# Hybrid delta-rule and differential-attention transformer block with squared-ReLU MLP

A Trainium2 kernel in Tile, and a series of changes to it. Each change is traced through the code, then its result is given.

The kernel normalises 512 rows of width 2048, turns them feature-major on the tensor engine, and splits the operands of its large projections into `hi` and `lo` parts whose three products add up in PSUM. Eight delta-rule heads run in pairs through `delta_proj` and `delta_scan`, four differential-attention heads follow, and all head outputs go through the DRAM tiles `yscr` into the `w_o` projection. The MLP handles `w_up` and `w_down` in 16 blocks of 512 features; 15 of the down projections use seven products in place of eight, and generators interleave up and down steps. Most weights stream through the tags `raw`, `hi` and `lo`; scratch tiles share the two slots of tag `m`. The framework derives all semaphores from tile accesses, and a tile gives up its slot after its last accessor.

## The inputs

The reference program's inputs, by name, type and shape:

~~~text
x: float32 [1, 512, 2048]
attn_norm: float32 [1, 2048]
w_in: float32 [1, 2048, 7184]
conv_w: float32 [1, 4, 3072]
a_log: float32 [1, 8]
dt_bias: float32 [1, 8]
dn_norm: float32 [1, 128]
lambda_q1: float32 [1, 128]
lambda_k1: float32 [1, 128]
lambda_q2: float32 [1, 128]
lambda_k2: float32 [1, 128]
df_norm: float32 [1, 256]
rel_bias: float32 [32, 4]
w_o: float32 [1, 2048, 2048]
mlp_norm: float32 [1, 2048]
w_up: float32 [1, 2048, 8192]
w_down: float32 [1, 8192, 2048]
final_norm: float32 [2048]
~~~

## The kernel

This version passes the check below.

~~~python
import math
from contextlib import ExitStack, nullcontext
import numpy as np
import concourse.bass as bass
import concourse.tile as tile
from concourse import mybir
from concourse._compat import with_exitstack
from concourse.masks import make_identity
F32 = mybir.dt.float32
F32R = mybir.dt.float32r
AF = mybir.ActivationFunctionType
ALU = mybir.AluOpType
AX = mybir.AxisListType.X
P = 128
S = 512
NT = S // P
D = 2048
KD = D // P
NH = 8
NF = 4
DFF = 8192
NB = 32
NEG = -1.0e30
@with_exitstack
def hybrid_block(ctx: ExitStack, tc: tile.TileContext, x, attn_norm, w_in, conv_w, a_log, dt_bias,
                 dn_norm, lq1, lk1, lq2, lk2, df_norm, rel_bias, w_o, mlp_norm, w_up, w_down,
                 final_norm, onehot, out):
    nc = tc.nc
    V, A, G, T = nc.vector, nc.scalar, nc.gpsimd, nc.tensor
    cp = ctx.enter_context(tc.tile_pool(name="cp", bufs=1))
    mp = ctx.enter_context(tc.tile_pool(name="mp", bufs=1))
    bp = ctx.enter_context(tc.tile_pool(name="bp", bufs=1))
    dp = ctx.enter_context(tc.tile_pool(name="dp", bufs=1, space=bass.MemoryType.DRAM))
    ps = ctx.enter_context(tc.tile_pool(name="ps", bufs=1, space=bass.MemoryType.PSUM))
    BUFS = {"p": 11, "w": 9, "m": 2, "u": 16, "raw": 6, "hi": 3, "lo": 3}
    uid = [0]
    def big(tag, shape, dt=F32, nm=None):
        uid[0] += 1
        return bp.tile(shape, dt, tag=tag, bufs=BUFS[tag], name=f"{nm or tag}_{uid[0]}")
    def small(n, nm="sm", dt=F32):
        uid[0] += 1
        return mp.tile([P, n], dt, tag=f"small{n}", bufs=8, name=f"{nm}_{uid[0]}")
    def acc():
        uid[0] += 1
        return ps.tile([P, 512], F32, tag="acc", bufs=4, name=f"acc_{uid[0]}")
    def bank():
        uid[0] += 1
        return ps.tile([P, 512], F32, tag="s", bufs=4, name=f"s_{uid[0]}")
    sps = bank
    def flat(t):
        return t.rearrange("p c s -> p (c s)")
    def quad(t):
        return t.rearrange("p (c s) -> p c s", c=NT)
    xt = []
    for t in range(NT):
        row = []
        for i in range(2):
            z = big("p", [P, 2, 512], nm="x")
            (nc.sync if i else A).dma_start(out=flat(z), in_=x[0, t * P:(t + 1) * P, i * 1024:(i + 1) * 1024])
            row += [z[:, 0, :], z[:, 1, :]]
        xt.append(row)
    ident = cp.tile([P, P], F32, name="ident")
    make_identity(nc, ident)
    ones = cp.tile([P, P], F32, name="ones")
    G.memset(ones, 1.0)
    upper = cp.tile([P, P], F32, name="upper")
    G.affine_select(upper, ones, [[1, P]], ALU.is_ge, 0.0, base=0, channel_multiplier=-1)
    slow = cp.tile([P, P], F32, name="slow")
    G.affine_select(slow, ones, [[-1, P]], ALU.is_gt, 0.0, base=0, channel_multiplier=1)
    flip = cp.tile([P, P], F32, name="flip")
    G.affine_select(flip, ones, [[1, P]], ALU.is_equal, 0.0, base=-(P - 1), channel_multiplier=1)
    mhalf = cp.tile([P, 16], F32, name="mhalf")
    G.memset(mhalf, -0.5)
    vrow = cp.tile([39, P], F32, name="vrow")
    for a, n, src in ((0, 16, attn_norm), (16, 16, mlp_norm), (32, 1, dn_norm), (33, 2, df_norm),
                      (35, 1, lq1), (36, 1, lk1), (37, 1, lq2), (38, 1, lk2)):
        A.dma_start(out=vrow[a:a + n, :], in_=src.rearrange("o (k p) -> (o k) p", p=P))
    crow = cp.tile([96, P], F32, name="crow")
    A.dma_start(out=crow, in_=conv_w[0].rearrange("j (k p) -> (j k) p", p=P))
    pv = sps()
    T.transpose(pv[:, 0:39], vrow, ident[:39, :39])
    vec = cp.tile([P, 39], F32, name="vec")
    V.tensor_copy(vec, pv[:, 0:39])
    pc = sps()
    T.transpose(pc[:, 0:96], crow, ident[:96, :96])
    cw = cp.tile([P, 96], F32, name="cw")
    V.tensor_scalar(cw, pc[:, 0:96], 0.5, None, op0=ALU.mult)
    g_attn, g_mlp, g_dn = vec[:, 0:16], vec[:, 16:32], vec[:, 32:33]
    g_df = cp.tile([P, 2], F32, name="g_df")
    lam_init = 0.8 - 0.6 * math.exp(-0.3 * 0)
    V.tensor_scalar(g_df, vec[:, 33:35], 1.0 - lam_init, None, op0=ALU.mult)
    alb = cp.tile([P, 16], F32, name="alb")
    A.dma_start(out=alb[:, 0:8], in_=bass.AP(a_log.tensor, a_log.offset, [[0, P], [1, 8]]))
    A.dma_start(out=alb[:, 8:16], in_=bass.AP(dt_bias.tensor, dt_bias.offset, [[0, P], [1, 8]]))
    ea = cp.tile([P, 8], F32, name="ea")
    A.activation(ea, alb[:, 0:8], AF.Exp)
    lp = cp.tile([P, 2], F32, name="lp")
    V.tensor_mul(lp[:, 0:1], vec[:, 35:36], vec[:, 36:37])
    V.tensor_mul(lp[:, 1:2], vec[:, 37:38], vec[:, 38:39])
    plam = sps()
    T.matmul(plam[:, 0:2], lhsT=ones, rhs=lp, start=True, stop=True)
    le = cp.tile([P, 2], F32, name="le")
    A.activation(le, plam[:, 0:2], AF.Exp)
    lam = cp.tile([P, 1], F32, name="lam")
    V.scalar_tensor_tensor(lam, le[:, 0:1], lam_init, le[:, 1:2], op0=ALU.add, op1=ALU.subtract)
    rb = cp.tile([P, NF], F32, name="rb")
    G.memset(rb, 0.0)
    G.memset(rb[32:33, :], NEG)
    A.dma_start(out=rb[0:NB, :], in_=rel_bias)
    oh = big("m", [P, 383], nm="oh")
    A.dma_start(out=oh, in_=onehot)
    prb = sps()
    T.matmul(prb[:NF, :383], lhsT=rb, rhs=oh, start=True, stop=True)
    rrow = big("m", [NF, 383], nm="rrow")
    V.tensor_copy(rrow, prb[:NF, :383])
    rscr = dp.tile([NF, 383], F32, name="rscr")
    A.dma_start(out=rscr, in_=rrow)
    def rsqrt(dst, src, n, scale, eps):
        t = small(n, "rs")
        G.tensor_scalar(t, src, scale, eps, op0=ALU.mult, op1=ALU.add)
        G.tensor_tensor(dst, t, mhalf[:, 0:n], op=ALU.pow)
    def load_w(src, shape, chain=True):
        raw = big("raw", [P, int(np.prod(shape[1:]))])
        with tc.issue_after(last_load[0].ins) if last_load[0] else nullcontext():
            d = nc.sync.dma_start(out=raw.rearrange("p (k n) -> p k n", k=shape[1]), in_=src)
        if chain:
            last_load[0] = d
        return raw
    last_load = [None]
    def parts(raw, k, tags=("hi", "lo")):
        n = raw.shape[1]
        hi, lo = (big(t, [P, n], F32R) for t in tags)
        A.activation(hi, raw, AF.Copy)
        V.tensor_sub(lo, raw, hi.bitcast(F32))
        return tuple(z.rearrange("p (k n) -> p k n", k=k) for z in (hi, lo))
    def split(src, shape, tags=("hi", "lo")):
        return parts(load_w(src, shape), shape[1], tags)
    def split_rows(psrc, scale):
        u = big("u", [P, 2, 512], F32R)
        hi, lo = u[:, 0, :], u[:, 1, :]
        if scale is None:
            A.activation(hi, psrc, AF.Copy)
            V.tensor_sub(lo, psrc, hi.bitcast(F32))
        else:
            A.activation(hi, psrc, AF.Identity, scale=scale)
            V.scalar_tensor_tensor(lo, psrc, scale, hi.bitcast(F32), op0=ALU.mult, op1=ALU.subtract)
        return hi, lo
    def to_feature_major(rows, rstd, scales):
        r = []
        for q in range(4):
            rq = []
            for t in range(NT):
                if t % 2 == 0:
                    z = big("w", [P, 2, 512], nm="un")
                V.tensor_scalar(z[:, t % 2, :], rows[t][q], rstd[t], None, op0=ALU.mult)
                rq.append(z[:, t % 2, :])
            for k in range(4 * q, 4 * q + 4):
                pt = bank()
                for t in range(NT):
                    T.transpose(pt[:, t * P:(t + 1) * P], rq[t][:, (k % 4) * P:(k % 4 + 1) * P], ident)
                r.append(split_rows(pt, scales[:, k:k + 1]))
        return r
    def sumsq(src, col, on_act):
        junk = big("m", [P, 512], nm="junk")
        if on_act:
            A.activation(junk, src, AF.Square, accum_out=col)
        else:
            V.scalar_tensor_tensor(junk, src, 1.0, src, op0=ALU.mult, op1=ALU.mult, accum_out=col)
    def rms_col(ss, eps):
        tot = small(1, "tot")
        V.tensor_reduce(tot, ss, axis=AX, op=ALU.add)
        rs = small(1, "rstd")
        rsqrt(rs, tot, 1, 1.0 / D, eps)
        return rs
    def rms_rows(rows, eps, on_act=(True, True, True, True)):
        r = []
        for t in range(NT):
            ss = small(4, "ss")
            for q in range(4):
                sumsq(rows[t][q], ss[:, q:q + 1], on_act[q])
            r.append(rms_col(ss, eps))
        return r
    def cols_steps(po, w, col, act):
        for u in range(2):
            hi, lo = split(w[u * 1024:(u + 1) * 1024, col:col + P].rearrange("(k p) n -> p k n", p=P), [P, 8, P])
            for j in range(8):
                k = u * 8 + j
                ah, al = act[k]
                T.matmul(po, lhsT=hi[:, j, :], rhs=ah, start=k == 0, stop=False)
                T.matmul(po, lhsT=hi[:, j, :], rhs=al, start=False, stop=False)
                T.matmul(po, lhsT=lo[:, j, :], rhs=ah, start=False, stop=k == KD - 1)
            yield
    def gemm_cols(w, col, act):
        po = acc()
        for _ in cols_steps(po, w, col, act):
            pass
        return po
    def gemm_rows(w, row0, nk, col, n, act, banks=acc):
        po = [banks() for _ in range(NT)]
        per = max(j for j in range(1, 1024 // n + 1) if nk % j == 0)
        for u in range(nk // per):
            r0 = row0 + u * per * P
            if callable(act):
                act(u * per)
            hi, lo = split(w[r0:r0 + per * P, col:col + n].rearrange("(k p) n -> p k n", p=P), [P, per, n])
            for j in range(per):
                k = u * per + j
                ah, al = act(k) if callable(act) else act[k]
                for t in range(NT):
                    o = po[t][:, 0:n]
                    st = slice(t * P, (t + 1) * P)
                    T.matmul(o, lhsT=ah[:, st], rhs=hi[:, j, :], start=k == 0, stop=False)
                    T.matmul(o, lhsT=ah[:, st], rhs=lo[:, j, :], start=False, stop=False)
                    T.matmul(o, lhsT=al[:, st], rhs=hi[:, j, :], start=False, stop=k == nk - 1)
        return po
    uT = to_feature_major(xt, rms_rows(xt, 1e-6, (True, False, True, False)), g_attn)
    W = w_in[0]
    C_Z, C_DQ, C_DK, C_DV = 3072, 4112, 5136, 6160
    sz = [big("w", [P, 2, NT, P], nm="sz") for _ in range(4)]
    ab = cp.tile([P, NT, 16], F32, name="ab")
    for lo_h, nh in ((0, 3), (3, 3), (6, 2)):
        n = nh * P + (16 if lo_h == 6 else 0)
        po = gemm_rows(W, 0, KD, C_Z + lo_h * P, n, uT, bank if lo_h == 3 else acc)
        for t in range(NT):
            th = big("w", [P, nh * P], nm="th")
            A.activation(th, po[t][:, 0:nh * P], AF.Tanh, scale=0.5)
            for i in range(nh):
                hd = lo_h + i
                V.scalar_tensor_tensor(sz[hd // 2][:, hd % 2, t, :], th[:, i * P:(i + 1) * P], 1.0,
                                       po[t][:, i * P:(i + 1) * P], op0=ALU.add, op1=ALU.mult)
            if lo_h == 6:
                V.tensor_copy(ab[:, t, :], po[t][:, nh * P:nh * P + 16])
    NS = NH * NT
    beta = cp.tile([P, NH, NT], F32, name="beta")
    gg = cp.tile([P, NH, NT], F32, name="gg")
    bv = ab[:, :, 0:8].rearrange("p t h -> p h t")
    av = ab[:, :, 8:16].rearrange("p t h -> p h t")
    def s32(nm):
        uid[0] += 1
        return mp.tile([P, NH, NT], F32, tag="s32", bufs=6, name=f"{nm}_{uid[0]}")
    e1 = s32("e1")
    A.activation(e1, bv, AF.Exp, scale=-1.0)
    V.tensor_scalar(e1, e1, 1.0, None, op0=ALU.add)
    V.reciprocal(beta, e1)
    xa = s32("xa")
    V.tensor_tensor(xa, av, alb[:, 8:16].unsqueeze(2).to_broadcast([P, NH, NT]), op=ALU.add)
    ex = s32("ex")
    A.activation(ex, xa, AF.Abs)
    A.activation(ex, ex, AF.Exp, scale=-1.0)
    dd = s32("dd")
    V.tensor_scalar(dd, ex, 2.0, None, op0=ALU.add)
    V.reciprocal(dd, dd)
    V.tensor_mul(ex, ex, dd)
    s2 = s32("s2")
    V.tensor_mul(s2, ex, ex)
    V.tensor_scalar(dd, s2, 1.0 / 17, 1.0 / 15, op0=ALU.mult, op1=ALU.add)
    for c in (13, 11, 9, 7, 5, 3, 1):
        V.tensor_mul(dd, dd, s2)
        V.tensor_scalar(dd, dd, 1.0 / c, None, op0=ALU.add)
    V.scalar_tensor_tensor(dd, ex, 2.0, dd, op0=ALU.mult, op1=ALU.mult)
    V.tensor_scalar(xa, xa, 0.0, None, op0=ALU.max)
    V.tensor_add(dd, dd, xa)
    V.scalar_tensor_tensor(gg, dd, -1.0, ea.unsqueeze(2).to_broadcast([P, NH, NT]), op0=ALU.mult, op1=ALU.mult)
    ggf = gg.rearrange("p h t -> p (h t)")
    dec = cp.tile([P, 3, NH, NT], F32, name="dec")
    for i, m in enumerate((upper, slow, ones)):
        pg = sps()
        T.matmul(pg[:, 0:NS], lhsT=m, rhs=ggf, start=True, stop=True)
        A.activation(dec[:, i].rearrange("p h t -> p (h t)"), pg[:, 0:NS], AF.Exp)
    def conv_silu(po, tile_i, dst):
        z = big("p", [P, 2, 512], nm="cv")
        c, th = z[:, 0, :], z[:, 1, :]
        A.activation(c, po, AF.Identity, scale=cw[:, 72 + tile_i:73 + tile_i])
        for sft in (1, 2, 3):
            j = 3 - sft
            V.scalar_tensor_tensor(c[:, sft:], po[:, 0:512 - sft], cw[:, 24 * j + tile_i:24 * j + tile_i + 1],
                                   c[:, sft:], op0=ALU.mult, op1=ALU.add)
        A.activation(th, c, AF.Tanh)
        V.scalar_tensor_tensor(dst, quad(th), 1.0, quad(c), op0=ALU.add, op1=ALU.mult)
    def bc(col, n=P):
        return col.unsqueeze(2).to_broadcast([P, NT, n])
    def b4(nm):
        return big("p" if nm in ("kq", "vT", "dm", "pT") else "w", [P, 8, P], nm=nm)
    def delta_proj(b):
        heads = (2 * b, 2 * b + 1)
        h0 = heads[0]
        hs = slice(h0, h0 + 2)
        kq = []
        vT = b4("vT")
        for i, hd in enumerate(heads):
            t = b4("kq").rearrange("p (c a) s -> p c a s", a=2)
            conv_silu(gemm_cols(W, 1024 + hd * P, uT), 8 + hd, t[:, :, 0, :])
            conv_silu(gemm_cols(W, hd * P, uT), hd, t[:, :, 1, :])
            conv_silu(gemm_cols(W, 2048 + hd * P, uT), 16 + hd, vT[:, 4 * i:4 * i + 4, :])
            kq.append(t)
        idx = [(i, c, 4 * i + c) for i in range(2) for c in range(NT)]
        nrm = small(16, "nrm")
        dm, pT = b4("dm"), b4("pT")
        for i in range(2):
            pk, pq = sps(), sps()
            for c in range(NT):
                T.transpose(pk[:, c * P:(c + 1) * P], kq[i][:, c, 0, :], ident)
            for c in range(NT):
                T.transpose(pq[:, c * P:(c + 1) * P], kq[i][:, c, 1, :], ident)
            for a, pp in ((0, pk), (1, pq)):
                for c in range(NT):
                    n = 8 * a + 4 * i + c
                    A.activation(dm[:, c, :], pp[:, c * P:(c + 1) * P], AF.Square, accum_out=nrm[:, n:n + 1])
        rn = small(16, "rn")
        rsqrt(rn, nrm, 16, 1.0, 1e-6)
        kn, qn = rn[:, 0:8], rn[:, 8:16]
        bt = beta[:, hs, :].rearrange("p h t -> p (h t)")
        bkn, bkn2, nbe, qn1 = (small(8, n) for n in ("bkn", "bkn2", "nbe", "qn1"))
        V.tensor_mul(bkn, bt, kn)
        V.tensor_mul(bkn2, bkn, kn)
        V.scalar_tensor_tensor(nbe, bkn2, -1.0, dec[:, 0, hs, :].rearrange("p h t -> p (h t)"), op0=ALU.mult, op1=ALU.mult)
        V.tensor_scalar(qn1, qn, P ** -0.5, None, op0=ALU.mult)
        for i in range(2):
            pw = sps()
            for c in range(NT):
                T.transpose(pw[:, c * P:(c + 1) * P], vT[:, 4 * i + c, :], ident)
            V.tensor_tensor(vT[:, 4 * i:4 * i + 4, :], quad(pw), bc(bkn[:, 4 * i:4 * i + 4]), op=ALU.mult)
        V.tensor_tensor(dm, slow.unsqueeze(1).to_broadcast([P, 8, P]),
                        gg[:, hs, :].rearrange("p h t -> p (h t)").unsqueeze(2).to_broadcast([P, 8, P]), op=ALU.mult)
        for i in range(2):
            hf = slice(4 * i, 4 * i + 4)
            pd = sps()
            T.matmul(pd, lhsT=upper, rhs=flat(dm[:, hf, :]), start=True, stop=True)
            A.activation(flat(dm[:, hf, :]), pd, AF.Exp)
            pe = sps()
            for c in range(NT):
                T.transpose(pe[:, c * P:(c + 1) * P], dm[:, 4 * i + c, :], ident)
            A.activation(flat(pT[:, hf, :]), pe, AF.Copy)
        G.affine_select(dm, dm, [[0, 8], [-1, P]], ALU.is_gt, 0.0, base=0, channel_multiplier=1)
        G.affine_select(pT, pT, [[0, 8], [1, P]], ALU.is_ge, 0.0, base=0, channel_multiplier=-1)
        for i in range(2):
            for c2 in range(2):
                pq = sps()
                n = 4 * i + 2 * c2
                for e in range(2):
                    c = 2 * c2 + e
                    T.matmul(pq[:, e * 256:(e + 1) * 256], lhsT=kq[i][:, c, 0, :],
                             rhs=kq[i][:, c, :, :].rearrange("p a s -> p (a s)"), start=True, stop=True)
                    V.scalar_tensor_tensor(dm[:, n + e, :], pq[:, e * 256:e * 256 + P], bkn2[:, n + e:n + e + 1],
                                           dm[:, n + e, :], op0=ALU.mult, op1=ALU.mult)
                V.tensor_tensor(pT[:, n:n + 2, :], pq.rearrange("p (a b s) -> p a b s", a=2, b=2)[:, :, 1, :],
                                pT[:, n:n + 2, :], op=ALU.mult)
        mscr = dp.tile([8, 4, 32, 32], F32, name=f"mscr_{h0}")
        tscr = dp.tile([8, 4, 32, 32], F32, name=f"tscr_{h0}")
        for b in range(4):
            A.dma_start(out=mscr[:, b].rearrange("c r s -> r c s"), in_=dm[32 * b:32 * b + 32, :, 32 * b:32 * b + 32])
        L = big("m", [P, 1024], nm="L")
        for r in range(4):
            A.dma_start(out=L[32 * r:32 * r + 32, :], in_=mscr.rearrange("c b r s -> (c b) (r s)"))
        V.memset(L[:, 0:1024:33], -1.0)
        Lv = L.rearrange("p (r s) -> p r s", r=32)
        work = big("m", [P, 4, 256], nm="X")
        X = work[:, 0, :].rearrange("p (r s) -> p r s", r=8)
        G.memset(X, 0.0)
        for r in range(4):
            G.memset(X[32 * r:32 * r + 32].rearrange("p r s -> p (r s)")[:, 8 * r:8 * r + 232:33], 1.0)
        for c in range(30, -1, -1):
            n = 32 - c
            tmp = work[:, 1 + c % 2, 0:8 * n].rearrange("p (r s) -> p r s", r=8)
            V.tensor_tensor(tmp, X[:, :, c:32], Lv[:, c:32, c].unsqueeze(1).to_broadcast([P, 8, n]), op=ALU.mult)
            V.tensor_reduce(X[:, :, c:c + 1], tmp, axis=AX, op=ALU.add, negate=True)
        tw = tscr.rearrange("c b (q r) s -> q (c b) (r s)", q=4)
        for r in range(4):
            A.dma_start(out=tw[r], in_=X[32 * r:32 * r + 32].rearrange("p r s -> p (r s)"))
        return dict(heads=heads, kq=kq, vb=vT, dm=dm, pT=pT, tscr=tscr, nbe=nbe, qn=qn1)
    def delta_scan(heads, kq, vb, dm, pT, tscr, nbe, qn):
        t0 = b4("t0")
        G.memset(t0, 0.0)
        for b in range(4):
            A.dma_start(out=t0[32 * b:32 * b + 32, :, 32 * b:32 * b + 32], in_=tscr[:, b].rearrange("c r s -> r c s"))
        ut = b4("ut")
        for i in range(2):
            hf = slice(4 * i, 4 * i + 4)
            pu = sps()
            for c in range(NT):
                T.transpose(pu[:, c * P:(c + 1) * P], t0[:, 4 * i + c, :], ident)
            A.activation(flat(ut[:, hf, :]), pu, AF.Copy)
        R = b4("R")
        for i in range(2):
            hf = slice(4 * i, 4 * i + 4)
            pr = sps()
            for c in range(NT):
                T.matmul(pr[:, c * P:(c + 1) * P], lhsT=dm[:, 4 * i + c, :], rhs=ut[:, 4 * i + c, :], start=True, stop=True)
            A.activation(flat(R[:, hf, :]), pr, AF.Copy)
        for i in range(2):
            hf = slice(4 * i, 4 * i + 4)
            pr = sps()
            for c in range(NT):
                T.matmul(pr[:, c * P:(c + 1) * P], lhsT=t0[:, 4 * i + c, :], rhs=R[:, 4 * i + c, :], start=True, stop=True)
            for a in range(2):
                rw, cl = slice(64 * a, 64 * a + 32), slice(64 * a + 32, 64 * a + 64)
                A.activation(ut[rw, hf, cl], quad(pr)[rw, :, cl], AF.Copy, scale=-1.0)
        t1, R2 = t0, R
        for i in range(2):
            hf = slice(4 * i, 4 * i + 4)
            pt1 = sps()
            for c in range(NT):
                T.transpose(pt1[:, c * P:(c + 1) * P], ut[:, 4 * i + c, :], ident)
            A.activation(flat(t1[:, hf, :]), pt1, AF.Copy)
            pr = sps()
            for c in range(NT):
                T.matmul(pr[0:64, c * 64:(c + 1) * 64], lhsT=dm[:, 4 * i + c, 0:64], rhs=ut[:, 4 * i + c, 64:128], start=True, stop=True)
            A.activation(R2[0:64, hf, 0:64], pr[0:64, 0:256].rearrange("p (c s) -> p c s", c=NT), AF.Copy)
        for i in range(2):
            hf = slice(4 * i, 4 * i + 4)
            pr = sps()
            for c in range(NT):
                T.matmul(pr[0:64, c * 64:(c + 1) * 64], lhsT=t1[0:64, 4 * i + c, 0:64], rhs=R2[0:64, 4 * i + c, 0:64], start=True, stop=True)
            A.activation(ut[0:64, hf, 64:128], pr[0:64, 0:256].rearrange("p (c s) -> p c s", c=NT), AF.Copy, scale=-1.0)
        kdec, o = R, t0
        for i, hd in enumerate(heads):
            pk = sps()
            for c in range(NT):
                T.transpose(pk[:, c * P:(c + 1) * P], kq[i][:, c, 0, :], ident)
            V.tensor_tensor(kdec[:, 4 * i:4 * i + 4, :], quad(pk), bc(dec[:, 1, hd, :]), op=ALU.mult)
        oss = small(8, "oss")
        state = [None, None]
        for c in range(NT):
            w = b4("scan")
            for i, hd in enumerate(heads):
                n = 4 * i + c
                rr_, y, S1, junk = (w[:, 4 * i + e, :] for e in range(4))
                S0 = state[i]
                if c == 0:
                    rr = vb[:, n, :]
                else:
                    p1 = sps()
                    T.matmul(p1[:, 0:P], lhsT=kq[i][:, c, 0, :], rhs=S0, start=True, stop=True)
                    rr = rr_
                    V.scalar_tensor_tensor(rr, p1[:, 0:P], nbe[:, n:n + 1], vb[:, n, :], op0=ALU.mult, op1=ALU.add)
                    p2 = sps()
                    T.matmul(p2[:, 0:P], lhsT=kq[i][:, c, 1, :], rhs=S0, start=True, stop=True)
                    A.activation(o[:, n, :], p2[:, 0:P], AF.Identity, scale=dec[:, 0, hd, c:c + 1])
                p3 = sps()
                T.matmul(p3[:, 0:P], lhsT=ut[:, n, :], rhs=rr, start=True, stop=True)
                A.activation(y, p3[:, 0:P], AF.Copy)
                if c < NT - 1:
                    p5 = sps()
                    T.matmul(p5[:, 0:P], lhsT=kdec[:, n, :], rhs=y, start=True, stop=True)
                    if c == 0:
                        A.activation(S1, p5[:, 0:P], AF.Copy)
                    else:
                        V.scalar_tensor_tensor(S1, S0, dec[:, 2, hd, c:c + 1], p5[:, 0:P], op0=ALU.mult, op1=ALU.add)
                    state[i] = S1
                p4 = sps()
                T.matmul(p4[:, 0:P], lhsT=pT[:, n, :], rhs=y, start=True, stop=True)
                if c == 0:
                    A.activation(o[:, n, :], p4[:, 0:P], AF.Copy)
                else:
                    V.tensor_add(o[:, n, :], p4[:, 0:P], o[:, n, :])
                A.activation(junk, o[:, n, :], AF.Square, accum_out=oss[:, n:n + 1])
        q2, fac = small(8, "q2"), small(8, "fac")
        V.tensor_mul(q2, qn, qn)
        V.tensor_mul(q2, q2, oss)
        rsqrt(fac, q2, 8, 1.0 / P, 1e-6)
        V.scalar_tensor_tensor(fac, fac, 0.5, qn, op0=ALU.mult, op1=ALU.mult)
        yt = ut.rearrange("p (i c) s -> p i (c s)", i=2)
        for i, hd in enumerate(heads):
            for c in range(NT):
                n = 4 * i + c
                V.scalar_tensor_tensor(o[:, n, :], o[:, n, :], fac[:, n:n + 1], sz[hd // 2][:, i, c, :], op0=ALU.mult, op1=ALU.mult)
            py = sps()
            for c in range(NT):
                T.transpose(py[:, c * P:(c + 1) * P], o[:, 4 * i + c, :], ident)
            A.activation(yt[:, i, :], py, AF.Identity, scale=g_dn)
        nc.sync.dma_start(out=yscr[heads[0] // 2], in_=yt.rearrange("p i s -> p (i s)"))
    yscr = [dp.tile([P, 1024], F32, name=f"yscr_{i}") for i in range(KD // 2)]
    before = None
    for b in range(NH // 2):
        now = delta_proj(b)
        if before:
            delta_scan(**before)
        before = now
    delta_scan(**before)
    def attention(hd, vt, voff):
        qT, kT = big("p", [P, 2, 512], nm="dq"), big("p", [P, 2, 512], nm="dk")
        for m in range(2):
            A.activation(kT[:, m, :], gemm_cols(W, C_DK + (2 * hd + m) * P, uT), AF.Copy)
            A.activation(qT[:, m, :], gemm_cols(W, C_DQ + (2 * hd + m) * P, uT), AF.Copy, scale=P ** -0.5)
        on = big("w", [P, NT, 256], nm="on")
        for i in range(NT):
            nk = (i + 1) * P
            far = max(nk - 256, 0)
            bs = bias[:, hd, 256 - (nk - far):256]
            ee, sm = big("w", [P, 2, 512], nm="e"), []
            for m in range(2):
                pl = sps()
                T.matmul(pl[:, 0:nk], lhsT=qT[:, m, i * P:(i + 1) * P], rhs=kT[:, m, 0:nk], start=True, stop=True)
                e = ee[:, m, :]
                V.tensor_add(e[:, far:nk], pl[:, far:nk], bs)
                if far:
                    A.activation(e[:, 0:far], pl[:, 0:far], AF.Copy)
                nm = small(1, "nm")
                V.tensor_reduce(nm, e[:, 0:nk], axis=AX, op=ALU.max, negate=True)
                s = small(1, "s")
                A.activation(e[:, 0:nk], e[:, 0:nk], AF.Exp, bias=nm, accum_out=s)
                sm.append(s)
            rs = [small(1, "r0"), small(1, "r1")]
            V.reciprocal(rs[0], sm[0])
            V.reciprocal(rs[1], sm[1])
            nl = small(1, "nl")
            V.scalar_tensor_tensor(nl, rs[1], -1.0, sm[0], op0=ALU.mult, op1=ALU.mult)
            V.tensor_mul(nl, nl, lam)
            V.scalar_tensor_tensor(ee[:, 0, 0:nk], ee[:, 1, 0:nk], nl, ee[:, 0, 0:nk], op0=ALU.mult, op1=ALU.add)
            pt = sps()
            for kb in range(i + 1):
                T.transpose(pt[:, kb * P:(kb + 1) * P], ee[:, 0, kb * P:(kb + 1) * P], ident)
            z = big("w", [P, 2, 512], nm="at")
            at, junk = z[:, 0, :], z[:, 1, 0:256]
            A.activation(at[:, 0:nk], pt[:, 0:nk], AF.Copy)
            po = sps()
            for kb in range(i + 1):
                T.matmul(po[:, 0:256], lhsT=at[:, kb * P:(kb + 1) * P], rhs=vt[kb][:, voff:voff + 256],
                         start=kb == 0, stop=kb == i)
            ot = on[:, i, :]
            A.activation(ot, po[:, 0:256], AF.Identity, scale=rs[0])
            ss = small(1, "ss1")
            A.activation(junk, ot, AF.Square, accum_out=ss)
            rstd = small(1, "rstd1")
            rsqrt(rstd, ss, 1, 1.0 / 256, 1e-5)
            V.tensor_scalar(ot, ot, rstd, None, op0=ALU.mult)
        yt = big("w", [P, 2, 512], nm="yt")
        for f in range(2):
            py = sps()
            for i in range(NT):
                T.transpose(py[:, i * P:(i + 1) * P], on[:, i, f * P:(f + 1) * P], ident)
            A.activation(yt[:, f, :], py, AF.Identity, scale=g_df[:, f:f + 1])
        nc.sync.dma_start(out=yscr[NH // 2 + hd], in_=yt.rearrange("p i s -> p (i s)"))
    bias = None
    for pair in range(2):
        po = gemm_rows(W, 0, KD, C_DV + pair * 512, 512, uT)
        vt = []
        for t in range(NT):
            if t % 2 == 0:
                z = big("p", [P, 2, 512], nm="dv")
            A.activation(z[:, t % 2, :], po[t], AF.Copy)
            vt.append(z[:, t % 2, :])
        if bias is None:
            hank = big("m", [P, 2, 512], nm="hank")
            with tc.issue_after(last_load[0].ins):
                nc.sync.dma_start(out=hank.rearrange("p i (a b) -> p (i a) b", a=2),
                                  in_=bass.AP(rscr.tensor, rscr.offset, [[1, P], [383, NF], [1, 256]]))
            bias = big("p", [P, NF, 256], nm="bias")
            for i in range(2):
                pb = bank()
                T.matmul(pb, lhsT=flip, rhs=hank[:, i, :], start=True, stop=True)
                V.tensor_copy(bias[:, 2 * i:2 * i + 2, :].rearrange("p a b -> p (a b)"), pb)
        attention(2 * pair, vt, 0)
        attention(2 * pair + 1, vt, 256)
    def half_tile():
        return big("p", [P, 2, 2, 256], nm="hf")
    def two(src):
        z = big("w", [P, 2, 2, 256], F32R, nm="op")
        A.activation(z[:, 0], src, AF.Copy)
        V.tensor_sub(z[:, 1], src, z[:, 0].bitcast(F32))
        return z[:, 0], z[:, 1]
    def seven_steps(left, f):
        a11, a21, a12, a22 = left[0][:, 0], left[0][:, 1], left[1][:, 0], left[1][:, 1]
        f["a12"] = two(a12)
        yield
        f["a11"] = two(a11)
        z = big("m", [P, 2, 2, 256], nm="s12")
        s1, s2 = z[:, 0], z[:, 1]
        V.tensor_add(s1, a21, a22)
        yield
        f["s1"] = two(s1)
        V.tensor_sub(s2, s1, a11)
        yield
        f["s2"] = two(s2)
        s4 = s1
        V.tensor_sub(s4, a12, s2)
        yield
        f["s4"] = two(s4)
        s3 = s2
        V.tensor_sub(s3, a11, a21)
        yield
        f["s3"] = two(s3)
        yield
        f["a22"] = two(a22)
        yield
    def product(bank, fac, wts, first, last_):
        (ah, al), (bh, bl) = fac, wts
        for k in range(2):
            for t in range(2):
                st = slice(t * P, (t + 1) * P)
                T.matmul(bank[t], lhsT=ah[:, k, st], rhs=bh[:, k, :], start=first and k == 0, stop=False, skip_group_check=True)
                T.matmul(bank[t], lhsT=ah[:, k, st], rhs=bl[:, k, :], start=False, stop=False, skip_group_check=True)
                T.matmul(bank[t], lhsT=al[:, k, st], rhs=bh[:, k, :], start=False, stop=last_ and k == 1, skip_group_check=True)
    def block_steps(f, w, row0, rows):
        for p in range(2):
            def quarter(i, j):
                r0, c0 = row0 + 256 * i, 1024 * j + 512 * p
                return load_w(w[r0:r0 + 256, c0:c0 + 512].rearrange("(k p) n -> p k n", p=P), [P, 2, 512])
            def add(bank, half, cg, op=ALU.add):
                for t in range(2):
                    dst = rows[2 * half + t][cg]
                    if op == ALU.add:
                        V.tensor_add(dst, bank[t], dst)
                    else:
                        V.tensor_sub(dst, dst, bank[t])
            b21, b11, b12, b22 = quarter(1, 0), quarter(0, 0), quarter(0, 1), quarter(1, 1)
            Y = [bank(), bank()]
            product(Y, f["a12"], parts(b21, 2), True, True)
            add(Y, 0, p)
            yield
            X = [acc(), acc()]
            product(X, f["a11"], parts(b11, 2), True, False)
            add(X, 0, p)
            yield
            t1 = b11
            V.tensor_sub(t1, b12, b11)
            Z = [acc(), acc()]
            product(Z, f["s1"], parts(t1, 2), True, False)
            add(Z, 1, p + 2)
            yield
            t2 = t1
            V.tensor_sub(t2, b22, t1)
            product(X, f["s2"], parts(t2, 2), False, False)
            add(X, 0, p + 2)
            yield
            product(Z, f["s4"], parts(b22, 2), False, True)
            add(Z, 0, p + 2)
            yield
            t3 = b12
            V.tensor_sub(t3, b22, b12)
            product(X, f["s3"], parts(t3, 2), False, True)
            add(X, 1, p)
            add(X, 1, p + 2)
            yield
            t4 = b21
            V.tensor_sub(t4, t2, b21)
            Y = [bank(), bank()]
            product(Y, f["a22"], parts(t4, 2), True, True)
            add(Y, 1, p, ALU.subtract)
            yield
    mixT = {}
    def mix(k):
        if k not in mixT:
            yt = load_w(yscr[k // 2].rearrange("p (k n) -> p k n", k=2), [P, 2, 512]).rearrange("p (k n) -> p k n", k=2)
            for i in range(2):
                mixT[k + i] = split_rows(yt[:, i, :], None)
        return mixT[k]
    h = [[None] * 4 for _ in range(NT)]
    ss = [small(4, "ss") for _ in range(NT)]
    for cgp in range(4):
        po = gemm_rows(w_o[0], 0, KD, cgp * 512, 512, mix, bank if cgp % 2 else acc)
        for i in range(2):
            xr = load_w(x[0, 2 * i * P:2 * (i + 1) * P, cgp * 512:(cgp + 1) * 512].rearrange("(t p) n -> p t n", p=P), [P, 2, 512])
            for t in (2 * i, 2 * i + 1):
                if cgp % 2 == 0:
                    z = big("p", [P, 2, 512], nm="h")
                    h[t][cgp], h[t][cgp + 1] = z[:, 0, :], z[:, 1, :]
                V.tensor_add(h[t][cgp], po[t], xr[:, (t % 2) * 512:(t % 2 + 1) * 512])
                sumsq(h[t][cgp], ss[t][:, cgp:cgp + 1], True)
    uT = to_feature_major(h, [rms_col(ss[t], 1e-6) for t in range(NT)], g_mlp)
    NBLK = DFF // 512
    def up_steps(b, j, left):
        z = half_tile()
        for k in range(2):
            po = sps()
            yield from cols_steps(po, w_up[0], (4 * b + 2 * j + k) * P, uT)
            r = big("m", [P, 512], nm="relu")
            A.activation(r, po, AF.Relu)
            A.activation(z[:, :, k, :], r.rearrange("p (i s) -> p i s", i=2), AF.Square)
        left.append(z)
    def run(g, n=None):
        for i, _ in enumerate(g):
            if n is not None and i + 1 >= n:
                return
    def up(b, j):
        return up_steps(b, j, lefts[b]) if b < NBLK else iter(())
    lefts = [[] for _ in range(NBLK)]
    facs = [{} for _ in range(NBLK)]
    run(up(0, 0))
    run(up(0, 1))
    run(seven_steps(lefts[0], facs[0]))
    run(up(1, 0))
    for b in range(NBLK - 2):
        down = block_steps(facs[b], w_down[0], 512 * b, h)
        for p in range(2):
            ups = up(b + 1, 1) if p == 0 else up(b + 2, 0)
            fac = seven_steps(lefts[b + 1], facs[b + 1]) if p == 1 else iter(())
            for i in range(7):
                next(down)
                next(fac, None)
                if i % 2 == 0:
                    next(ups, None)
            run(ups)
    down = block_steps(facs[NBLK - 2], w_down[0], 512 * (NBLK - 2), h)
    ups = up(NBLK - 1, 1)
    for i in range(7):
        next(down)
        if i % 2 == 0:
            next(ups, None)
    run(ups)
    lft = lefts[NBLK - 1]
    fac = [[two(lft[j][:, i]) for i in range(2)] for j in range(2)]
    wts = {}
    def plain_steps(t):
        for cg in range(4):
            po = bank()
            for j in range(2):
                if (cg, j) not in wts:
                    r0 = 512 * (NBLK - 1) + 256 * j
                    wts[cg, j] = split(w_down[0, r0:r0 + 256, cg * 512:(cg + 1) * 512].rearrange("(k p) n -> p k n", p=P),
                                       [P, 2, 512], ("u", "u"))
                bh, bl = wts[cg, j]
                ah, al = fac[j][t // 2]
                st = slice((t % 2) * P, (t % 2 + 1) * P)
                for k in range(2):
                    T.matmul(po, lhsT=ah[:, k, st], rhs=bh[:, k, :], start=j == 0 and k == 0, stop=False)
                    T.matmul(po, lhsT=ah[:, k, st], rhs=bl[:, k, :], start=False, stop=False)
                    T.matmul(po, lhsT=al[:, k, st], rhs=bh[:, k, :], start=False, stop=j == 1 and k == 1)
            V.tensor_add(h[t][cg], po, h[t][cg])
            yield
    steps = [plain_steps(t) for t in range(NT)]
    for i in range(7):
        next(down)
        next(steps[0 if i < 4 else 1], None)
    for _ in down:
        pass
    gfin = []
    for i in range(2):
        z = big("raw", [P, 2, 512], nm="gfin")
        with tc.issue_after(last_load[0].ins):
            nc.sync.dma_start(out=flat(z), in_=bass.AP(final_norm.tensor, final_norm.offset + i * 1024, [[0, P], [1, 1024]]))
        gfin += [z[:, 0, :], z[:, 1, :]]
    for t in range(NT):
        run(steps[t])
        ss = small(4, "ss")
        for q in range(4):
            sumsq(h[t][q], ss[:, q:q + 1], True)
            V.tensor_mul(h[t][q], h[t][q], gfin[q])
        rs = rms_col(ss, 1e-6)
        for q in range(4):
            if q % 2:
                A.activation(h[t][q], h[t][q], AF.Copy, scale=rs)
            else:
                V.tensor_scalar(h[t][q], h[t][q], rs, None, op0=ALU.mult)
            nc.sync.dma_start(out=out[0, t * P:(t + 1) * P, q * 512:(q + 1) * 512], in_=h[t][q])
def _onehot():
    import math as m
    oh = np.zeros((128, 383), np.float32)
    for t in range(383):
        rel = 255 - t
        if rel < 0:
            oh[32, t] = 1.0
            continue
        b = rel if rel < 16 else min(31, 16 + int(m.log(rel / 16) / m.log(8) * 16))
        oh[b, t] += 1.0
        oh[31, t] -= 1.0
    return oh
_INS = ['x', 'attn_norm', 'w_in', 'conv_w', 'a_log', 'dt_bias', 'dn_norm', 'lambda_q1', 'lambda_k1',
        'lambda_q2', 'lambda_k2', 'df_norm', 'rel_bias', 'w_o', 'mlp_norm', 'w_up', 'w_down', 'final_norm']
def kernel(**inputs):
    import concourse.bacc as bacc
    from concourse.bass_utils import run_bass_kernel_spmd
    nc = bacc.Bacc("TRN2", target_bir_lowering=False, num_devices=1)
    arrays, args = {}, []
    for name in _INS + ["onehot"]:
        a = _onehot() if name == "onehot" else np.ascontiguousarray(inputs[name])
        arrays[f"in_{name}_dram"] = a
        args.append(nc.dram_tensor(f"in_{name}_dram", a.shape, mybir.dt.from_np(a.dtype), kind="ExternalInput").ap())
    args.append(nc.dram_tensor("out_0_dram", (1, S, D), F32, kind="ExternalOutput").ap())
    with tile.TileContext(nc) as tc:
        hybrid_block(tc, *args)
    r = run_bass_kernel_spmd(nc, [arrays], core_ids=[0])
    return r.results[0]["out_0_dram"]
~~~

## The check

Each version is built for the chip and then run in the instruction-level simulator with its race detector on. The run must end, and the outputs must be finite and agree with the reference within bounds. A version can fail by a data race (a PSUM bank conflict among them), a semaphore race, a deadlock, NaN or inf, wrong values, a read of memory that it has not written, or a refusal by the build. The simulator fills memory that was never written with NaN and refuses most reads of bytes that still belong to an earlier tile. Tile gives a tile its slot at its first write; tiles of one tag take their slots in the order in which the code first writes them, while other ready work may be reordered; a deadlock over slots is found when the kernel is built.

## Change 1, to the kernel above

This one passes the check and is taken as given; a later change starts from it.

~~~diff
--- before.py
+++ after.py
@@ -664,10 +664,29 @@
         for k in range(2):
             po = sps()
             yield from cols_steps(po, w_up[0], (4 * b + 2 * j + k) * P, uT)
-            r = big("m", [P, 512], nm="relu")
-            A.activation(r, po, AF.Relu)
-            A.activation(z[:, :, k, :], r.rearrange("p (i s) -> p i s", i=2), AF.Square)
+            squared_relu(z, k, po)
         left.append(z)
+    def squared_relu(z, k, po):
+        r = big("m", [P, 512], nm="relu")
+        A.activation(r, po, AF.Relu)
+        A.activation(z[:, :, k, :], r.rearrange("p (i s) -> p i s", i=2), AF.Square)
+    def up_first():
+        po = [acc() for _ in range(4)]
+        for u in range(KD // 2):
+            hi, lo = split(w_up[0, u * 256:(u + 1) * 256, 0:512].rearrange("(k p) n -> p k n", p=P), [P, 2, 512])
+            for j in range(2):
+                k = 2 * u + j
+                ah, al = uT[k]
+                for c in range(4):
+                    st = slice(c * P, (c + 1) * P)
+                    T.matmul(po[c], lhsT=hi[:, j, st], rhs=ah, start=k == 0, stop=False)
+                    T.matmul(po[c], lhsT=hi[:, j, st], rhs=al, start=False, stop=False)
+                    T.matmul(po[c], lhsT=lo[:, j, st], rhs=ah, start=False, stop=k == KD - 1)
+        for j in range(2):
+            z = half_tile()
+            for k in range(2):
+                squared_relu(z, k, po[2 * j + k])
+            lefts[0].append(z)
     def run(g, n=None):
         for i, _ in enumerate(g):
             if n is not None and i + 1 >= n:
~~~

## Change 2, to the kernel above

~~~diff
--- before.py
+++ after.py
@@ -698,6 +698,12 @@
         if i % 2 == 0:
             next(ups, None)
     run(ups)
+    gfin = []
+    for i in range(2):
+        z = big("m", [P, 2, 512], nm="gfin")
+        with tc.issue_after(last_load[0].ins):
+            nc.sync.dma_start(out=flat(z), in_=bass.AP(final_norm.tensor, final_norm.offset + i * 1024, [[0, P], [1, 1024]]))
+        gfin += [z[:, 0, :], z[:, 1, :]]
     lft = lefts[NBLK - 1]
     fac = [[two(lft[j][:, i]) for i in range(2)] for j in range(2)]
     wts = {}
@@ -724,12 +730,6 @@
         next(steps[0 if i < 4 else 1], None)
     for _ in down:
         pass
-    gfin = []
-    for i in range(2):
-        z = big("raw", [P, 2, 512], nm="gfin")
-        with tc.issue_after(last_load[0].ins):
-            nc.sync.dma_start(out=flat(z), in_=bass.AP(final_norm.tensor, final_norm.offset + i * 1024, [[0, P], [1, 1024]]))
-        gfin += [z[:, 0, :], z[:, 1, :]]
     for t in range(NT):
         run(steps[t])
         ss = small(4, "ss")
~~~

The change loads the two `gfin` tiles earlier, ahead of the last block's plain down projection, and takes them from tag `m` in place of `raw`. Two things are to be checked: whether every `junk` tile that `sumsq` writes in the final loop can get one of the two `m` slots while `gfin` is still to be read, and whether all earlier `m` tiles are released before the `gfin` loads.

`BUFS` gives `m` two slots, and `gfin` is two `m` tiles. `V.tensor_mul(h[t][q], h[t][q], gfin[q])` reads the first for q = 0, 1 and the second for q = 2, 3 in all four trips, so neither is released before trip 3. Each `sumsq` also first writes a `junk` from `m`. It reads `h[t][q]`, which the multiply after it overwrites, so that multiply waits for it.

Ahead of the loads, the last `relu` is squared inside `run(ups)`, and the last `s12` is read inside the block loop. Both slots are free, and the two loads take them. `two`, `plain_steps` and `block_steps` use no `m` tile.

In trip 0, q = 0, `junk` needs a slot while 2 of 2 are held. Releasing the first `gfin` needs the q = 0 multiply, which waits for this very activation. Releasing the second needs the q = 2 multiply, which waits for a `sumsq` whose `junk` is the third of the loop, behind the blocked one. Neither slot can come free, and the circle is closed.

Verdict: it deadlocks.

Result: the version deadlocked.

~~~text
DeadlockException: Deadlock detected!
Tile junk_2905_17212 (needed by I-17213, InstActivation from kernel.py::166) is waiting for a slot of tag 'm' of pool 'bp' (bufs=2); all of that tag's slots are held by gfin_2841_16901, gfin_2842_16903.
If the tiles on a line above must be live at the same time, raise bufs= for their tag or give some of them another tag.
  line 770, in kernel: with tile.TileContext(nc) as tc:
~~~

## Change 3, on top of change 1

~~~diff
--- before.py
+++ after.py
@@ -56,9 +56,20 @@
         row = []
         for i in range(2):
             z = big("p", [P, 2, 512], nm="x")
-            (nc.sync if i else A).dma_start(out=flat(z), in_=x[0, t * P:(t + 1) * P, i * 1024:(i + 1) * 1024])
+            nc.sync.dma_start(out=flat(z), in_=x[0, t * P:(t + 1) * P, i * 1024:(i + 1) * 1024])
             row += [z[:, 0, :], z[:, 1, :]]
         xt.append(row)
+    def sumsq(src, col, on_act):
+        junk = big("m", [P, 512], nm="junk")
+        if on_act:
+            A.activation(junk, src, AF.Square, accum_out=col)
+        else:
+            V.scalar_tensor_tensor(junk, src, 1.0, src, op0=ALU.mult, op1=ALU.mult, accum_out=col)
+    xss = []
+    for t in range(NT):
+        xss.append(small(4, "ss"))
+        for q in range(4):
+            sumsq(xt[t][q], xss[t][:, q:q + 1], q % 2 == 0)
     ident = cp.tile([P, P], F32, name="ident")
     make_identity(nc, ident)
     ones = cp.tile([P, P], F32, name="ones")
@@ -103,21 +114,9 @@
     A.activation(le, plam[:, 0:2], AF.Exp)
     lam = cp.tile([P, 1], F32, name="lam")
     V.scalar_tensor_tensor(lam, le[:, 0:1], lam_init, le[:, 1:2], op0=ALU.add, op1=ALU.subtract)
-    rb = cp.tile([P, NF], F32, name="rb")
-    G.memset(rb, 0.0)
-    G.memset(rb[32:33, :], NEG)
-    A.dma_start(out=rb[0:NB, :], in_=rel_bias)
-    oh = big("m", [P, 383], nm="oh")
-    A.dma_start(out=oh, in_=onehot)
-    prb = sps()
-    T.matmul(prb[:NF, :383], lhsT=rb, rhs=oh, start=True, stop=True)
-    rrow = big("m", [NF, 383], nm="rrow")
-    V.tensor_copy(rrow, prb[:NF, :383])
-    rscr = dp.tile([NF, 383], F32, name="rscr")
-    A.dma_start(out=rscr, in_=rrow)
     def rsqrt(dst, src, n, scale, eps):
         t = small(n, "rs")
-        G.tensor_scalar(t, src, scale, eps, op0=ALU.mult, op1=ALU.add)
+        V.tensor_scalar(t, src, scale, eps, op0=ALU.mult, op1=ALU.add)
         G.tensor_tensor(dst, t, mhalf[:, 0:n], op=ALU.pow)
     def load_w(src, shape, chain=True):
         raw = big("raw", [P, int(np.prod(shape[1:]))])
@@ -152,7 +151,10 @@
             for t in range(NT):
                 if t % 2 == 0:
                     z = big("w", [P, 2, 512], nm="un")
-                V.tensor_scalar(z[:, t % 2, :], rows[t][q], rstd[t], None, op0=ALU.mult)
+                if t % 2:
+                    A.activation(z[:, t % 2, :], rows[t][q], AF.Copy, scale=rstd[t])
+                else:
+                    V.tensor_scalar(z[:, t % 2, :], rows[t][q], rstd[t], None, op0=ALU.mult)
                 rq.append(z[:, t % 2, :])
             for k in range(4 * q, 4 * q + 4):
                 pt = bank()
@@ -160,26 +162,12 @@
                     T.transpose(pt[:, t * P:(t + 1) * P], rq[t][:, (k % 4) * P:(k % 4 + 1) * P], ident)
                 r.append(split_rows(pt, scales[:, k:k + 1]))
         return r
-    def sumsq(src, col, on_act):
-        junk = big("m", [P, 512], nm="junk")
-        if on_act:
-            A.activation(junk, src, AF.Square, accum_out=col)
-        else:
-            V.scalar_tensor_tensor(junk, src, 1.0, src, op0=ALU.mult, op1=ALU.mult, accum_out=col)
-    def rms_col(ss, eps):
-        tot = small(1, "tot")
-        V.tensor_reduce(tot, ss, axis=AX, op=ALU.add)
-        rs = small(1, "rstd")
-        rsqrt(rs, tot, 1, 1.0 / D, eps)
+    def rms_cols(ss, n, eps):
+        tot = small(n, "tot")
+        V.tensor_reduce(tot, ss.rearrange("p (n q) -> p n q", n=n), axis=AX, op=ALU.add)
+        rs = small(n, "rstd")
+        rsqrt(rs, tot, n, 1.0 / D, eps)
         return rs
-    def rms_rows(rows, eps, on_act=(True, True, True, True)):
-        r = []
-        for t in range(NT):
-            ss = small(4, "ss")
-            for q in range(4):
-                sumsq(rows[t][q], ss[:, q:q + 1], on_act[q])
-            r.append(rms_col(ss, eps))
-        return r
     def cols_steps(po, w, col, act):
         for u in range(2):
             hi, lo = split(w[u * 1024:(u + 1) * 1024, col:col + P].rearrange("(k p) n -> p k n", p=P), [P, 8, P])
@@ -213,7 +201,7 @@
                     T.matmul(o, lhsT=ah[:, st], rhs=lo[:, j, :], start=False, stop=False)
                     T.matmul(o, lhsT=al[:, st], rhs=hi[:, j, :], start=False, stop=k == nk - 1)
         return po
-    uT = to_feature_major(xt, rms_rows(xt, 1e-6, (True, False, True, False)), g_attn)
+    uT = to_feature_major(xt, [rms_cols(ss, 1, 1e-6) for ss in xss], g_attn)
     W = w_in[0]
     C_Z, C_DQ, C_DK, C_DV = 3072, 4112, 5136, 6160
     sz = [big("w", [P, 2, NT, P], nm="sz") for _ in range(4)]
@@ -267,6 +255,18 @@
         pg = sps()
         T.matmul(pg[:, 0:NS], lhsT=m, rhs=ggf, start=True, stop=True)
         A.activation(dec[:, i].rearrange("p h t -> p (h t)"), pg[:, 0:NS], AF.Exp)
+    rb = cp.tile([P, NF], F32, name="rb")
+    G.memset(rb, 0.0)
+    G.memset(rb[32:33, :], NEG)
+    A.dma_start(out=rb[0:NB, :], in_=rel_bias)
+    oh = big("m", [P, 383], nm="oh")
+    A.dma_start(out=oh, in_=onehot)
+    prb = sps()
+    T.matmul(prb[:NF, :383], lhsT=rb, rhs=oh, start=True, stop=True)
+    rrow = big("m", [NF, 383], nm="rrow")
+    V.tensor_copy(rrow, prb[:NF, :383])
+    rscr = dp.tile([NF, 383], F32, name="rscr")
+    A.dma_start(out=rscr, in_=rrow)
     def conv_silu(po, tile_i, dst):
         z = big("p", [P, 2, 512], nm="cv")
         c, th = z[:, 0, :], z[:, 1, :]
@@ -646,7 +646,7 @@
                 mixT[k + i] = split_rows(yt[:, i, :], None)
         return mixT[k]
     h = [[None] * 4 for _ in range(NT)]
-    ss = [small(4, "ss") for _ in range(NT)]
+    ss = small(16, "ss")
     for cgp in range(4):
         po = gemm_rows(w_o[0], 0, KD, cgp * 512, 512, mix, bank if cgp % 2 else acc)
         for i in range(2):
@@ -656,8 +656,9 @@
                     z = big("p", [P, 2, 512], nm="h")
                     h[t][cgp], h[t][cgp + 1] = z[:, 0, :], z[:, 1, :]
                 V.tensor_add(h[t][cgp], po[t], xr[:, (t % 2) * 512:(t % 2 + 1) * 512])
-                sumsq(h[t][cgp], ss[t][:, cgp:cgp + 1], True)
-    uT = to_feature_major(h, [rms_col(ss[t], 1e-6) for t in range(NT)], g_mlp)
+                sumsq(h[t][cgp], ss[:, 4 * t + cgp:4 * t + cgp + 1], True)
+    rs = rms_cols(ss, NT, 1e-6)
+    uT = to_feature_major(h, [rs[:, t:t + 1] for t in range(NT)], g_mlp)
     NBLK = DFF // 512
     def up_steps(b, j, left):
         z = half_tile()
@@ -695,8 +696,7 @@
         return up_steps(b, j, lefts[b]) if b < NBLK else iter(())
     lefts = [[] for _ in range(NBLK)]
     facs = [{} for _ in range(NBLK)]
-    run(up(0, 0))
-    run(up(0, 1))
+    up_first()
     run(seven_steps(lefts[0], facs[0]))
     run(up(1, 0))
     for b in range(NBLK - 2):
@@ -755,7 +755,7 @@
         for q in range(4):
             sumsq(h[t][q], ss[:, q:q + 1], True)
             V.tensor_mul(h[t][q], h[t][q], gfin[q])
-        rs = rms_col(ss, 1e-6)
+        rs = rms_cols(ss, 1, 1e-6)
         for q in range(4):
             if q % 2:
                 A.activation(h[t][q], h[t][q], AF.Copy, scale=rs)
~~~

The change computes the input's square sums right after its loads, merges the second norm's statistics into one tile, moves the `rb` block, shifts work between engines, and calls `up_first`. Two things are to be checked: whether the columns written to the 16-wide `ss` match the grouping `rms_cols` reduces, and whether `up_first` fills `lefts[0]` with the same features in the same order from four free `acc` banks.

The `w_o` loop writes `ss[:, 4 * t + cgp:4 * t + cgp + 1]` for t and cgp from 0 to 3, sixteen distinct columns, once each. `rms_cols(ss, NT, 1e-6)` views them as `"p (n q) -> p n q"` with n = 4, so group t holds columns 4t to 4t + 3, the four 512-wide quarters of row tile t. The sum covers D = 2048 elements, and `rs[:, t:t + 1]` goes to row tile t. `mhalf` has 16 columns, enough for n = 4. The 4-wide tiles passed with n = 1 form one group.

The last `acc` tiles before `up_first` belong to cgp = 2. `V.tensor_add` reads them into `h`, whose square sums feed `rs` and so `uT`, which every matmul of `up_first` needs: four banks are free. Bank c takes weight columns c * P onward; 8 trips of 2 give k = 0 to 15, start at 0, stop at `KD - 1`. `po[2 * j + k]` then fills half tile j at k, the columns `(4 * b + 2 * j + k) * P` with b = 0. The moved `rscr` store still precedes the `hank` load.

Verdict: it passes the check.

Result: the version passed the check.

## Change 4, on top of change 3

~~~diff
--- before.py
+++ after.py
@@ -91,7 +91,8 @@
     pv = sps()
     T.transpose(pv[:, 0:39], vrow, ident[:39, :39])
     vec = cp.tile([P, 39], F32, name="vec")
-    V.tensor_copy(vec, pv[:, 0:39])
+    V.tensor_scalar(vec[:, 0:32], pv[:, 0:32], D ** 0.5, None, op0=ALU.mult)
+    V.tensor_copy(vec[:, 32:39], pv[:, 32:39])
     pc = sps()
     T.transpose(pc[:, 0:96], crow, ident[:96, :96])
     cw = cp.tile([P, 96], F32, name="cw")
~~~

The change multiplies columns 0 to 31 of `vec` by `D ** 0.5` as they leave `pv`, and copies columns 32 to 38 unscaled. Two things are to be checked: whether the scale of `g_attn` and `g_mlp` and the `1.0 / D` in `rms_cols` together give the reference's norm, and whether the two writes cover every column of `vec` that `g_dn`, `g_df` and `lp` read.

`rms_cols` scales the square sum by `1.0 / D`, adds eps and raises it to -0.5, so `rstd` is the whole 1/rms and `to_feature_major` already yields rows of unit rms. `split_rows(pt, scales[:, k:k + 1])` then multiplies by the gain, which now carries `D ** 0.5` = 45.25. `g_attn` and `g_mlp` are columns 0 to 31, so both norms come out 45.25 times too large.

The two writes cover columns 0 to 31 and 32 to 38, all 39. `g_dn` reads 32, `g_df` 33 and 34, `lp` 35 to 38, each unscaled and defined.

The first `uT` feeds `gemm_rows`, and `ab` holds logits 45.25 times those of the version it starts from. `A.activation(e1, bv, AF.Exp, scale=-1.0)` is the first Exp over them. fp32 overflows above e^88.72, so each of the 128 * 8 * 4 = 4096 logits that was below -1.96 before the scaling, an ordinary value for a sigmoid gate, now gives inf. That is met before the wrong values that all later stages would carry.

Verdict: it produces NaN or inf.

Result: the version produced NaN or inf.

~~~text
NonfiniteError: dt.float32@ab_352_set:[[64, 128], [1, 8], [16, 4]]_acted has 95 nonfinite elements, 2.3193359375%
~~~
